# A change to a kernel

A Trainium2 kernel in Tile. Each change is traced through the code before it is run; then its result is given, and at the end why.

## The inputs

From the reference program:

~~~python
D_MODEL = 1024
BATCH = 1
SEQ = 256
DEPTH = 2
GRID_W = 64
CTX_LEN = 256
A_WIDTH = 512
A_GROUPS = 4
A_GROUP_DIM = A_WIDTH // A_GROUPS
A_CHUNK = 128
B_HEADS = 4
B_HEAD_DIM = 64
B_QK = B_HEADS * 2 * B_HEAD_DIM
B_V = B_HEADS * 2 * B_HEAD_DIM
Q_BLOCK = 128
ROPE_BASE = 10000.0
C_HEADS = 4
C_HEAD_DIM = 128
C_WIDTH = C_HEADS * C_HEAD_DIM
C_CONV = 3
GDN_CHUNK = 64
N_BRANCHES = 3
D_FF = 2816
FFN_CONV = 3
EPS = 1e-6
IN_SPLITS = (A_WIDTH, A_WIDTH, B_QK, B_QK, B_V, C_WIDTH, C_WIDTH, C_WIDTH, C_WIDTH,
             2 * C_HEADS, 2 * C_HEADS, N_BRANCHES * D_MODEL)
D_IN = sum(IN_SPLITS)
kernel_name = 'hybrid_gated_branch_diffusion_block'
~~~

The reference program's inputs, by name, type and shape:

~~~text
x: float32 [1, 256, 1024]
c: float32 [1, 1024]
ctx: float32 [1, 256, 1024]
c_ctx: float32 [1024]
w_mod: float32 [2, 1024, 6144]
b_mod: float32 [2, 6144]
norm1_g: float32 [2, 1024]
w_in: float32 [2, 1024, 7696]
sgu_norm_g: float32 [2, 4, 128]
sgu_w: float32 [2, 4, 128, 128]
sgu_b: float32 [2, 4, 128]
w_a_br: float32 [2, 512, 1024]
q_norm_g: float32 [2, 64]
k_norm_g: float32 [2, 64]
lambda_q1: float32 [2, 64]
lambda_k1: float32 [2, 64]
lambda_q2: float32 [2, 64]
lambda_k2: float32 [2, 64]
subln_g: float32 [2, 128]
w_b_br: float32 [2, 512, 1024]
conv_qkv_w: float32 [2, 3, 1536]
a_log: float32 [2, 2, 4]
dt_bias: float32 [2, 2, 4]
gdn_norm_g: float32 [2, 128]
w_c_br: float32 [2, 512, 1024]
w_o: float32 [2, 1024, 1024]
norm2_g: float32 [2, 1024]
w_up: float32 [2, 1024, 5632]
conv_ffn_w: float32 [2, 3, 5632]
w_down: float32 [2, 2816, 1024]
~~~

## The kernel

This version passes the check below. Parts that the changes do not touch are left out, as marked.

~~~python
import itertools
import math
from contextlib import ExitStack
import numpy as np
import concourse.bass as bass
import concourse.tile as tile
from concourse import mybir
F32 = mybir.dt.float32
F32R = mybir.dt.float32r
BF16 = mybir.dt.bfloat16
I32 = mybir.dt.int32
AF = mybir.ActivationFunctionType
ALU = mybir.AluOpType
AX = mybir.AxisListType
PSUM = bass.MemoryType.PSUM
L = 2
D = 1024
NT = 512
SEQ = 256
DFF = 2816
EPS = 1e-6
NEG = -30000.0
AHEAD = 300000
NFQ = 6
PO = {}
_o = 0
for _n, _w in (("bmod", 48), ("n1g", 8), ("n2g", 8), ("cq", 36), ("cf", 132), ("sg", 4), ("sub", 1), ("gn", 1),
               ("alog", 8), ("dtb", 8), ("qg", 64), ("kg", 64)):
    PO[_n] = (_o, _o + _w)
    _o += _w
NP = _o
NPP = PO["cq"][0]
CO = {}
# ... lines 34 to 38 left out
NCST = _o
NFIRST = CO["tri0"][0]
NKEEP = CO["mE"][0]
def shape_constants():
    c = np.zeros((128, NCST), np.float32)
    def put(name, a):
        s, e = CO[name]
        c[:, s:e] = np.asarray(a, np.float32).reshape(128, e - s)
# ... lines 47 to 69 left out
    put("eye4", np.tile(np.eye(32), (4, 1)))
# ... lines 71 to 74 left out
    col = (t % 64).astype(np.float32)[:, None] * inv
    cs, sn = np.zeros((SEQ, 2, 2, nf), np.float32), np.zeros((SEQ, 2, 2, nf), np.float32)
    for i, a in enumerate((row, col)):
        cs[:, i, 0] = cs[:, i, 1] = np.cos(a)
        sn[:, i, 0], sn[:, i, 1] = -np.sin(a), np.sin(a)
    put("cos", cs.reshape(2, 128, 64).transpose(1, 0, 2))
    put("sin", sn.reshape(2, 128, 64).transpose(1, 0, 2))
    return c
def host_layout(i):
# ... lines 84 to 92 left out
    def fm(a):
        l, k, m = a.shape
        return a.reshape(l, k // 128, 128, m // 128, 128).transpose(0, 3, 2, 1, 4)
# ... lines 96 to 108 left out
    def put(name, a):
        s, e = PO[name]
        pr[:, :, s:e] = a
    def cols(a):
        return a.reshape(L, -1, 128).transpose(0, 2, 1)
    def rep(a):
        return np.broadcast_to(a.reshape(L, 1, -1), (L, 128, a.reshape(L, -1).shape[1]))
# ... lines 116 to 121 left out
    put("sg", i["sgu_norm_g"].transpose(0, 2, 1))
    put("sub", i["subln_g"][:, :, None])
    put("gn", i["gdn_norm_g"][:, :, None])
    for name, key in (("alog", "a_log"), ("dtb", "dt_bias")):
# ... lines 126 to 135 left out
def body(tc, a, out, dbg=None):
    nc = tc.nc
    es = ExitStack()
    with es:
        _Kernel(tc, a, out, es, dbg).run()
class _Kernel:
    def __init__(self, tc, a, out, es, dbg):
        self._gt = (None, None)
        self.tc, self.nc, self.a, self.out, self.dbg = tc, tc.nc, a, out, dbg or {}
        pool = lambda n, b, **k: es.enter_context(tc.tile_pool(name=n, bufs=b, **k))
        self.cp = pool("cp", 1)
        self.wp = pool("wp", 2)
        self.hp = pool("hp", 1)
        self.sp = pool("sp", 1)
        self.tp = pool("tp", 3)
        self.dp = pool("dp", 1, space=bass.MemoryType.DRAM)
        self.ps = pool("ps", 1, space=PSUM)
    def dump(self, name, ap):
        if name in self.dbg:
            self.nc.sync.dma_start(out=self.dbg[name], in_=ap)
    def slot(self, i, name, shape, dt=F32):
        return self.sp.tile(shape, dt, tag=f"S{i}", name=name)
    def tmp(self, name, shape, dt=F32, tag="t2", bufs=None):
        return self.tp.tile(shape, dt, tag=tag, name=name, **({} if bufs is None else {"bufs": bufs}))
    def small(self, name, shape, tag=None, bufs=1):
        return self.cp.tile(shape, F32, tag=tag or name, name=name, bufs=bufs)
    BANKS = {"p": 2, "g": 3, "a": 2, "b": 1}
    def bank(self, tag, name):
        return self.ps.tile([128, 512], F32, tag=tag, name=name, bufs=self.BANKS[tag])
    def C(self, name):
        s, e = CO[name]
        return self.cst0[:, s:e] if e <= NFIRST else self.cst[:, s - NFIRST:e - NFIRST]
    def P(self, l, name, j=None, n=1):
        s, e = PO[name]
        par = self.part[:, l, :] if e <= NPP else self.par[l]
        off = 0 if e <= NPP else NPP
        if j is None:
            return par[:, s - off:e - off]
        return par[:, s - off + j:s - off + j + n]
    def tt(self, out, a, b, op):
        self.nc.vector.tensor_tensor(out=out, in0=a, in1=b, op=op)
    def mul(self, out, a, b):
        self.tt(out, a, b, ALU.mult)
    def add(self, out, a, b):
        self.tt(out, a, b, ALU.add)
    def sub(self, out, a, b):
        self.tt(out, a, b, ALU.subtract)
    def ts(self, out, a, s1, s2, op0, op1):
        self.nc.vector.tensor_scalar(out=out, in0=a, scalar1=s1, scalar2=s2, op0=op0, op1=op1)
    def stt(self, out, a, s, b, op0, op1):
        self.nc.vector.scalar_tensor_tensor(out=out, in0=a, scalar=s, in1=b, op0=op0, op1=op1)
    def act(self, out, a, f, scale=1.0, bias=0.0, **k):
        self.nc.scalar.activation(out, a, f, bias=bias, scale=scale, **k)
    def mm(self, out, lhsT, rhs, start=True, stop=True, **k):
        self.nc.tensor.matmul(out, lhsT, rhs, start=start, stop=stop, **k)
    def rsqrt(self, out, src, scale, bias, chain):
        nc = self.nc
        shape = list(out.shape)
        v, t = (self.cp.tile(shape, F32, tag="rsq" + n + chain, name="rsq" + n, bufs=1) for n in "vt")
        if isinstance(bias, float):
            self.ts(v, src, scale, bias, ALU.mult, ALU.add)
        else:
            self.stt(v, src, scale, bias, ALU.mult, ALU.add)
        nc.vector.tensor_scalar(out=t.bitcast(I32), in0=v.bitcast(I32), scalar1=1, scalar2=None,
                                op0=ALU.arith_shift_right)
        self.ts(out.bitcast(I32), t.bitcast(I32), -1.0, float(0x5F3759DF), ALU.mult, ALU.add)
        for _ in range(3):
            self.mul(t, out, out)
            self.stt(t, t, -0.5, v, ALU.mult, ALU.mult)
            self.stt(out, t, 1.5, out, ALU.add, ALU.mult)
    def split(self, hi, lo, src):
        self.act(hi, src, AF.Copy)
        self.sub(lo, src, hi.bitcast(F32))
    def wload(self, src, n):
        r = self.wp.tile([128, n], F32, tag="wr", name="wr", bufs=3)
        self.nc.sync.dma_start(out=r, in_=src)
        return r
    def wblock(self, src, n, step):
        hi, lo = [], []
        r = self.wload(src, n)
        for s in range(0, n, step):
            m = min(step, n - s)
            h = self.wp.tile([128, m], F32R, tag="wh", name="wh", bufs=4)
            o = self.wp.tile([128, m], F32R, tag="wl", name="wl", bufs=4)
            self.split(h, o, r[:, s:s + m])
            hi.append(h)
            lo.append(o)
        return hi, lo
    def mm3(self, ps, wh, wl, xh, xl, first, last):
        self.mm(ps, wh, xh, start=first, stop=False)
        self.mm(ps, wl, xh, start=False, stop=False)
        self.mm(ps, wh, xl, start=False, stop=last)
    def proj_fm(self, src, kt, xh, xl, c0, ps):
        wh, wl = self.wblock(src, kt * 128, 512)
        for k in range(kt):
            i, s = k // 4, slice(k % 4 * 128, k % 4 * 128 + 128)
            self.mm3(ps[:, :NT - c0], wh[i][:, s], wl[i][:, s], xh[:, k, c0:], xl[:, k, c0:], k == 0, k == kt - 1)
    def first_w(self, srcs, i):
        w = []
        for src in srcs:
            wh, wl = self.wblock(src[:, 4 * i:4 * i + 4].rearrange("p k m -> p (k m)"), 512, 512)
            w.append((wh[0], wl[0]))
        return w
    def proj_first(self, srcs, xh, xl, c0, pss):
        n = NT - c0
        for i in range(2):
            next(self.rest, None)
            for j0 in range(0, len(srcs), 4):
                js = range(j0, min(j0 + 4, len(srcs)))
                if i == 0 and j0 > 0:
                    next(self.rest, None)
                w = self.ahead or self.first_w([srcs[j] for j in js], i)
                self.ahead = None
                order = [(k, j) for k in range(4) for j in js]
                if i == 1:
                    order.sort(key=lambda t: t[1])
                for k, j in order:
                    s = slice(128 * k, 128 * k + 128)
                    kk = 4 * i + k
                    wh, wl = w[j - j0]
                    self.mm3(pss[j][:, :n], wh[:, s], wl[:, s], xh[:, kk, c0:], xl[:, kk, c0:], kk == 0, kk == 7)
    def run(self):
        nc = self.nc
        self.ahead = None
        xf, N = self.start()
        xsrc = self.a["xT"]
        for l in range(L):
            last = l == L - 1
            if l > 0:
                self.load_par(l)
            hh, hl = self.norm_end(N)
            c0 = 256 if last else 0
            xf, N = self.mixer(l, hh, hl, xsrc, c0)
            hh, hl = self.norm_end(N)
            N = self.ffn(l, hh, hl, xf, c0, self.mod(1, range(4), (9, 10)) if not last else iter(()))
            if not last:
                xsrc = self.dp.tile([128, 8, NT], F32, tag="xs", name="xs")
                for j in range(2):
                    nc.scalar.dma_start(out=xsrc[:, 4 * j:4 * j + 4], in_=xf.t[j])
        for j in range(2):
            nc.sync.dma_start(out=self.out[:, 4 * j:4 * j + 4], in_=xf.t[j][:, :, 256:512])
    def load_par(self, l, eng=None):
        self.par[l] = self.cp.tile([128, NP - NPP], F32, tag="par", name="par")
        (eng or self.nc.scalar).dma_start(out=self.par[l], in_=self.a["par"][:, l, NPP:])
    def start(self):
        nc = self.nc
        cT = self.cp.tile([128, 8, 2], F32, tag="cT", name="cT")
        nc.sync.dma_start(out=cT, in_=self.a["cT"])
        self.cst0 = self.cp.tile([128, NFIRST], F32, tag="cst0", name="cst0")
        nc.sync.dma_start(out=self.cst0, in_=self.a["cst"][:, :NFIRST])
        self.part = self.cp.tile([128, L, NPP], F32, tag="part", name="part")
        nc.sync.dma_start(out=self.part, in_=self.a["par"][:, :, :NPP])
        xf = self.load_x(self.a["xT"], nc.sync)
        self.par = {}
        self.sc = self.cp.tile([128, 8, 32], F32, tag="scond", name="scond")
        nc.vector.memset(self.sc, 0.0)
        self.act(self.sc[:, :, 0:2], cT, AF.Silu)
        self.modv = [self.small(f"modv{l}", [128, 48, 2]) for l in range(L)]
        self.nlam = {}
        order = [(g, kb) for g in (2, 0, 3, 1) for kb in range(2)]
        wm = {}
        for (g, kb), i in zip(order, (1, 2, 3, 6, 7, 8, 9, 10)):
            if g == 3 and kb == 0:
                self.ahead = self.first_w([self.a["wfm"][0, j] for j in range(4)], 0)
            wm[g, kb] = self.mod_load(0, g, kb, i)
        mods = itertools.islice(self.mod(0, (2, 0, 3, 1), (0,), "g", wm), 3, None, 4)
        N = self.norm_begin(0, 0, xf, 0, mods=mods)
        for k in range(8):
            self.norm_add(N, k)
        return xf, N
    def load_rest(self):
        nc = self.nc
        self.load_par(0, nc.sync)
        self.cst = self.cp.tile([128, NKEEP - NFIRST], F32, tag="cst", name="cst")
        nc.sync.dma_start(out=self.cst, in_=self.a["cst"][:, NFIRST:NKEEP])
        mk = self.tmp("mk", [128, 256])
        nc.sync.dma_start(out=mk, in_=self.a["cst"][:, NKEEP:])
        self.identb = self.cp.tile([128, 128], BF16, tag="identb", name="identb")
        nc.vector.tensor_copy(self.identb, self.C("ident"))
        self.maskb = self.cp.tile([128, 2, 128], BF16, tag="maskb", name="maskb")
        nc.vector.tensor_copy(self.maskb.rearrange("p a b -> p (a b)"), mk)
    def load_x(self, src, eng=None):
        t = [self.slot(4 + j, f"xf{j}", [128, 4, NT]) for j in range(2)]
        for j in range(2):
            (eng or self.nc.scalar).dma_start(out=t[j], in_=src[:, 4 * j:4 * j + 4])
        return _Two(t)
    def lam(self, l):
        nc = self.nc
        lt = self.tmp("lamt", [128, 256])
        nc.scalar.dma_start(out=lt, in_=self.a["lam"][l])
        v = lt.rearrange("p (a b d) -> p a b d", a=2, b=2)
        pr = self.tmp("lamp", [128, 2, 64])
        s = self.small("lams", [128, 2])
        self.mul(pr, v[:, :, 0], v[:, :, 1])
        nc.vector.tensor_reduce(out=s, in_=pr, axis=AX.X, op=ALU.add)
        self.act(s, s, AF.Exp)
        li = 0.8 - 0.6 * math.exp(-0.3 * l)
        t = self.nlam[l] = self.small("nlam", [128, 1])
        self.sub(t, s[:, 1:2], s[:, 0:1])
        nc.vector.tensor_scalar_add(t, t, -li)
    def mod_load(self, l, g, kb, slot):
        r = self.slot(slot, "wm", [128, 4, 512])
        self.nc.sync.dma_start(out=r, in_=self.a["wmod"][l, g, kb])
        return r
    def mod(self, l, groups, slots, tag="a", loaded=None):
        at = itertools.cycle(slots)
        for g in groups:
            pm = None
            for kb in range(2):
                r = self.mod_load(l, g, kb, next(at)) if loaded is None else loaded[g, kb]
                if pm is None:
                    pm = self.bank(tag, "pmod")
                for q in range(4):
                    self.mm(pm[32 * q:32 * q + 32, :], self.sc[:, 4 * kb + q, :], r[:, q, :], start=kb == 0, stop=kb == 1)
                if kb == 0:
                    yield
            m4 = self.tmp("m4", [128, 512])
            self.nc.vector.transpose(m4, pm)
            mv = m4.rearrange("p (j b r) -> p b j r", b=4, r=32)
            pc = self.bank("b", "pmc")
            for b in range(4):
                self.mm(pc[32 * b:32 * b + 32, 0:8], self.C("eye4"), mv[:, b, :, 0:2], tile_position=(0, 32 * b))
            self.add(self.modv[l][:, 4 * g:4 * g + 4, :], pc[:, 0:8].rearrange("p (j v) -> p j v", v=2),
                     self.P(l, "bmod", 4 * g, 4).unsqueeze(2).to_broadcast([128, 4, 2]))
            yield
    def norm_begin(self, l, n, xf, c0, slots=(), mods=None):
        N = dict(l=l, n=n, xf=xf, c0=c0, mods=mods, s=24 * n)
        N["xn"] = _Two([self.slot(i, "xn", [128, 4, NT]) for i in slots]) if slots else xf
        N["a1"] = self.small(f"a1_{l}{n}", [128, 8, 2])
        N["hh"] = self.hp.tile([128, 8, NT], F32R, tag="hh", name="hh")
        N["hl"] = self.hp.tile([128, 8, NT], F32R, tag="hl", name="hl")
        N["sum"] = self.tmp("sqs", [128, NT - c0], tag="go", bufs=4)
        if mods is None:
            self.norm_gain(N, 0, 8)
        return N
    def norm_gain(self, N, k0, k1):
        g = self.P(N["l"], "n2g" if N["n"] else "n1g", k0, k1 - k0).unsqueeze(2).to_broadcast([128, k1 - k0, 2])
        self.stt(N["a1"][:, k0:k1], self.modv[N["l"]][:, N["s"] + 8 + k0:N["s"] + 8 + k1, :], 1.0, g, ALU.add, ALU.mult)
    @staticmethod
    def halves(c0):
        return [(v, slice(256 * v, 256 * v + 256)) for v in range(c0 // 256, 2)]
    def norm_add(self, N, k):
        x, c0 = N["xf"], N["c0"]
        if k == 0:
            self.act(N["sum"], x[:, k, c0:], AF.Square)
        else:
            sq = self.tmp("sq", [128, NT - c0])
            self.act(sq, x[:, k, c0:], AF.Square)
            self.add(N["sum"], N["sum"], sq)
        if N["mods"] is None:
            for v, cs in self.halves(c0):
                self.nc.vector.tensor_scalar_mul(N["xn"][:, k, cs], x[:, k, cs], N["a1"][:, k, v:v + 1])
    def norm_end(self, N):
        c0, mods, hh, hl, xn, a1, s = (N[i] for i in ("c0", "mods", "hh", "hl", "xn", "a1", "s"))
        mv = self.modv[N["l"]]
        nt = (NT - c0) // 128
        halves = self.halves(c0)
        pss = self.bank("b", "pss")
        for t in range(nt):
            self.mm(pss[:, t:t + 1], N["sum"][:, t * 128:t * 128 + 128], self.C("ones")[:, 0:1])
        rs = self.small("rs", [128, 4], bufs=2)
        self.rsqrt(rs[:, :nt], pss[:, :nt], 1.0 / D, EPS, "n")
        pb = self.bank("a", "pb")
        for t in range(nt):
            self.mm(pb[:, 128 * t:128 * t + 128], rs[:, t:t + 1].to_broadcast([128, 128]), self.C("ident"))
        for k in range(8):
            if mods is None:
                self.mul(xn[:, k, c0:], xn[:, k, c0:], pb[:, :NT - c0])
                for v, cs in halves:
                    sh = mv[:, s + k, v:v + 1]
                    self.act(hh[:, k, cs], xn[:, k, cs], AF.Identity, bias=sh)
                    self.stt(hl[:, k, cs], xn[:, k, cs], sh, hh[:, k, cs].bitcast(F32), ALU.add, ALU.subtract)
        def rest():
            for k0 in (0, 4):
                for k in range(k0, k0 + 4):
                    self.mul(xn[:, k, c0:], xn[:, k, c0:], pb[:, :NT - c0])
                next(mods)
                self.norm_gain(N, k0, k0 + 4)
                for k in range(k0, k0 + 4):
                    for v, cs in halves:
                        sc, sh = a1[:, k, v:v + 1], mv[:, s + k, v:v + 1]
                        self.act(hh[:, k, cs], xn[:, k, cs], AF.Identity, scale=sc, bias=sh)
                        self.ts(xn[:, k, cs], xn[:, k, cs], sc, sh, ALU.mult, ALU.add)
                    self.sub(hl[:, k, c0:], xn[:, k, c0:], hh[:, k, c0:].bitcast(F32))
                yield
        self.rest = iter(()) if mods is None else rest()
        return hh, hl
    def mixer(self, l, hh, hl, xsrc, c0):
        self.l, self.hh, self.hl, self.c0 = l, hh, hl, c0
        g = self.gdn_begin()
        self.gdn_qv(g)
        self.gdn_beta(g)
        with self.tc.high_priority(offset=AHEAD):
            self.gdn_keys(g)
            U = self.gdn_solve(g)
        for _ in self.mod(l, range(4, 12), (5, 6, 7, 8, 9)):
            pass
        self.attn_project()
        with self.tc.high_priority(offset=AHEAD):
            self.gdn_intra(g)
            o = self.gdn_scan(g, U)
        ya = self.sgu()
        z = self.gdn_z()
        self.lam(l)
        yb = self.attn_core()
        yacc = self.branch(0, self.parts(ya, "ya", 4, 5), None, False)
        with self.tc.high_priority(offset=AHEAD):
            yc = self.gdn_out(o, z)
        yacc = self.branch(2, self.parts(yc, "yc", 4, 5), yacc, False)
        yh, yl = self.branch(1, self.parts(yb, "yb", 7, 8), yacc, True)
        xf = self.load_x(xsrc)
        N = self.norm_begin(l, 1, xf, c0, (6, 7))
        for m in range(8):
            p = self.bank("pg"[m % 2], "pwo")
            self.proj_fm(self.a["wo"][l, m], 8, _Two(yh), _Two(yl), c0, p)
            self.resid(l, 16, m, xf, p, c0, 0.5)
            self.norm_add(N, m)
        return xf, N
    def resid(self, l, s, m, xf, p, c0, scale):
        if self._gt[0] != (l, s):
            gt = self.small("gt", [128, 8, 2], bufs=2)
            self._gt = (l, s), gt
            self.nc.vector.tensor_scalar_mul(gt, self.modv[l][:, s:s + 8, :], scale)
        gt = self._gt[1]
        for v in range(c0 // 256, 2):
            cs = slice(256 * v, 256 * v + 256)
            ps = slice(256 * v - c0, 256 * v - c0 + 256)
            self.stt(xf[:, m, cs], p[:, ps], gt[:, m, v:v + 1], xf[:, m, cs], ALU.mult, ALU.add)
    def parts(self, y, name, s0, s1):
        h = self.slot(s0, name + "h", [128, 4, NT], F32R)
        lo = self.slot(s1, name + "l", [128, 4, NT], F32R)
        for k in range(4):
            self.split(h[:, k, self.c0:], lo[:, k, self.c0:], y[:, k, self.c0:])
        return h, lo
    def branch(self, i, y, acc, final):
        l, c0 = self.l, self.c0
        yh, yl = y
        n = NT - c0
        if acc is None:
            acc = [self.slot((6, 1)[j], f"yacc{j}", [128, 4, NT]) for j in range(2)]
        if final:
            oh = [self.slot((9, 3)[j], f"yoh{j}", [128, 4, NT], F32R) for j in range(2)]
            ol = [self.slot((2, 10)[j], f"yol{j}", [128, 4, NT], F32R) for j in range(2)]
        wb = None
        for m in range(8):
            pg = self.bank("p", "pg")
            self.proj_fm(self.a["wfm"][l, 20 + 8 * i + m], 8, self.hh, self.hl, c0, pg)
            sg = self.tmp("sg", [128, n])
            self.act(sg, pg[:, :n], AF.Tanh, scale=0.5)
            if m % 2 == 0:
                wb = self.wblock(self.a["wbr"][l, i, m // 2], 1024, 512)
            pb = self.bank("p", "pbr")
            for k in range(4):
                s = slice(k * 128, k * 128 + 128)
                self.mm3(pb[:, :n], wb[0][m % 2][:, s], wb[1][m % 2][:, s], yh[:, k, c0:], yl[:, k, c0:], k == 0, k == 3)
            dst = acc[m // 4][:, m % 4, c0:]
            if i == 0:
                self.stt(dst, sg, 1.0, pb[:, :n], ALU.add, ALU.mult)
            else:
                t = self.tmp("bt", [128, n])
                self.stt(t, sg, 1.0, pb[:, :n], ALU.add, ALU.mult)
                self.add(dst, dst, t)
            if final:
                self.split(oh[m // 4][:, m % 4, c0:], ol[m // 4][:, m % 4, c0:], dst)
        return (oh, ol) if final else acc
    def sgu(self):
        nc, l, c0 = self.nc, self.l, self.c0
        gu = self.slot(10, "gu", [128, 4, NT])
        for m in range(4):
            p = self.bank("p", "pu")
            self.proj_fm(self.a["wfm"][l, 16 + m], 8, self.hh, self.hl, c0, p)
            self.act(gu[:, m, c0:], p[:, :NT - c0], AF.Gelu_apprx_tanh)
        wb = self.tp.tile([128, 2, 4, 128], F32, tag="gS", name="sguwb", bufs=1)
        wT, bs = wb[:, 0], wb[:, 1]
        nc.scalar.dma_start(out=wT, in_=self.a["sguw"][l])
        nc.scalar.dma_start(out=bs, in_=self.a["sgub"][l].rearrange("p (g i) -> p g i", g=4))
        def use(gr, t0, p):
            gv = self.tmp("gv", [128, 2, 2, 128])
            self.act(gv, p.rearrange("p (t g c) -> p t g c", t=2, g=2), AF.Gelu_apprx_tanh)
            sq = self.tmp("gsq", [128, 2, 2, 128])
            self.act(sq, gv, AF.Square)
            ss = self.small("gss", [128, 2, 2], bufs=2)
            nc.vector.tensor_reduce(out=ss, in_=sq, axis=AX.X, op=ALU.add)
            self.rsqrt(ss, ss, 1.0 / 128, EPS, "s")
            self.mul(gv, gv, ss.unsqueeze(3).to_broadcast([128, 2, 2, 128]))
            pm = self.bank("g", "pmix")
            pv = pm.rearrange("p (g t i) -> p g t i", g=2, t=2)
            for t in range(2):
                for g in range(2):
                    self.mm(pv[:, g, t], gv[:, t, g, :], wT[:, 2 * gr + g, :])
            for g in range(2):
                G = 2 * gr + g
                mx = self.tmp("mx", [128, 2, 128])
                self.stt(mx, pv[:, g], self.P(l, "sg", G), bs[:, G].unsqueeze(1).to_broadcast([128, 2, 128]),
                         ALU.mult, ALU.add)
                d = gu[:, G, t0 * 128:t0 * 128 + 256].rearrange("p (t i) -> p t i", t=2)
                self.mul(d, d, mx)
        for gr in range(2):
            self.proj_tm(6 + gr, c0, lambda t0, p, gr=gr: use(gr, t0, p))
        self.dump(f"ya{l}", gu)
        return gu
    def proj_tm(self, g, c0, use):
        pairs = range(c0 // 256, 2)
        pt = {i: self.bank("p", f"ptm{i}") for i in pairs}
        for kb in range(2):
            wh, wl = self.wblock(self.a["wtm"][self.l, g, kb].rearrange("p k m -> p (k m)"), 1024, 512)
            for i in pairs:
                for tt in range(2):
                    o = pt[i][:, 256 * tt:256 * tt + 256]
                    xs = slice((2 * i + tt) * 128, (2 * i + tt) * 128 + 128)
                    for kk in range(4):
                        k = kb * 4 + kk
                        j, ws = kk // 2, slice(kk % 2 * 256, kk % 2 * 256 + 256)
                        f = k == 0 and tt == 0
                        self.mm(o, self.hh[:, k, xs], wh[j][:, ws], start=f, stop=False, skip_group_check=True)
                        self.mm(o, self.hl[:, k, xs], wh[j][:, ws], start=False, stop=False, skip_group_check=True)
                        self.mm(o, self.hh[:, k, xs], wl[j][:, ws], start=False, stop=k == 7, skip_group_check=True)
        for i in pairs:
            use(2 * i, pt[i])
    def attn_project(self):
        nc, l, c0 = self.nc, self.l, self.c0
        tabs = {}
        for nm in ("q", "k"):
            g = self.P(l, nm + "g")
            ct = self.small(f"ct{nm}", [128, 2, 64])
            st = self.small(f"st{nm}", [128, 2, 64])
            self.mul(ct, self.C("cos").rearrange("p (t d) -> p t d", t=2), g.unsqueeze(1).to_broadcast([128, 2, 64]))
            gs = g.rearrange("p (a b f) -> p a b f", a=2, b=2)[:, :, ::-1, :]
            for t in range(2):
                self.mul(st[:, t].rearrange("p (a b f) -> p a b f", a=2, b=2),
                         self.C("sin")[:, 64 * t:64 * t + 64].rearrange("p (a b f) -> p a b f", a=2, b=2), gs)
            tabs[nm] = (g, ct, st)
        qT = self.slot(7, "qhT", [128, 4, NT])
        kT = self.slot(8, "akT", [128, 4, NT])
        vB = self.slot(9, "vB", [128, 4, 512])
        self.aq, self.ak, self.av = qT, kT, vB
        self.qscale = self.small("qscale", [128, 4, 8])
        def use_qk(nm, dstT, gr):
            g, ct, st = tabs[nm]
            def use(t0, p):
                p8 = self.tmp("axq", [128, 2, 4, 64], tag="ta", bufs=3)
                self.act(p8, p.rearrange("p (t h d) -> p t h d", t=2, d=64), AF.Copy)
                sq = self.tmp("asq", [128, 2, 4, 64], tag="ta", bufs=3)
                self.act(sq, p8, AF.Square)
                ss = self.small("qkss", [128, 2, 4], bufs=2)
                nc.vector.tensor_reduce(out=ss, in_=sq, axis=AX.X, op=ALU.add)
                rs = self.small("qkrs", [128, 2, 4], bufs=2)
                self.rsqrt(rs, ss, 1.0 / 64, EPS, "q")
                xc = self.tmp("axc", [128, 2, 4, 64], tag="ta", bufs=3)
                if t0 == 0:
                    self.mul(xc, p8, g.unsqueeze(1).unsqueeze(1).to_broadcast([128, 2, 4, 64]))
                else:
                    xs = sq
                    self.mul(xc, p8, ct.unsqueeze(2).to_broadcast([128, 2, 4, 64]))
                    p5 = p8.rearrange("p t h (a b f) -> p t h a b f", a=2, b=2, f=16)
                    x5 = xs.rearrange("p t h (a b f) -> p t h a b f", a=2, b=2)
                    s5 = st.rearrange("p t (a b f) -> p t a b f", a=2, b=2)
                    for t in range(2):
                        for b in range(2):
                            self.mul(x5[:, t, :, :, b, :], p5[:, t, :, :, 1 - b, :],
                                     s5[:, t, :, b, :].unsqueeze(1).to_broadcast([128, 4, 2, 16]))
                    self.add(xc, xc, xs)
                if nm == "k":
                    self.mul(xc, xc, rs.unsqueeze(3).to_broadcast([128, 2, 4, 64]))
                else:
                    nc.vector.tensor_scalar_mul(self.qscale[:, t0:t0 + 2, 4 * gr:4 * gr + 4], rs, 0.125)
                pt = self.bank("a", "pqkT")
                pv = pt.rearrange("p (h t) -> p h t", h=2)
                for h in range(2):
                    for t in range(2):
                        nc.tensor.transpose(pv[:, h, 128 * t:128 * t + 128],
                                            xc[:, t, 2 * h:2 * h + 2, :].rearrange("p m d -> p (m d)"),
                                            self.C("ident"))
                self.act(dstT[:, 2 * gr:2 * gr + 2, 128 * t0:128 * t0 + 256], pv, AF.Copy)
            return use
        for gr in range(2):
            self.proj_tm(gr, 0, use_qk("k", kT, gr))
        for gr in range(2):
            self.proj_tm(2 + gr, 0, lambda t0, p, gr=gr: self.act(
                vB[:, t0:t0 + 2, 256 * gr:256 * gr + 256], p.rearrange("p (t c) -> p t c", t=2), AF.Copy))
        for gr in range(2):
            self.proj_tm(4 + gr, c0, use_qk("q", qT, gr))
    def attn_core(self):
        nc, l, c0 = self.nc, self.l, self.c0
        yb = self.slot(2, "yb", [128, 4, NT])
        gain = self.small("subg", [128, 1], bufs=2)
        li = 0.8 - 0.6 * math.exp(-0.3 * l)
        nc.vector.tensor_scalar_mul(gain, self.P(l, "sub"), 1.0 - li)
        for t in range(c0 // 128, 4):
            nk = 256 if t < 2 else 512
# ... lines 626 to 629 left out
            for h in range(4):
                pr = self.tp.tile([128, 2, 512], F32, tag="p4", name="pr", bufs=2)
# ... lines 632 to 635 left out
                for m in range(2):
# ... lines 637 to 640 left out
                    pss.append(p)
                self.stt(mx, mx, -1.0, qs, ALU.mult, ALU.mult)
                for m in range(2):
                    self.act(pr[:, m, :nk], pss[m][:, :nk], AF.Exp, scale=qs[:, m:m + 1], bias=mx[:, m:m + 1],
                             accum_out=sm[:, m:m + 1])
                w = self.small("w1", [128, 1], bufs=3)
                nc.vector.reciprocal(w, sm[:, 1:2])
                self.stt(w, w, sm[:, 0:1], self.nlam[l], ALU.mult, ALU.mult)
                nc.vector.tensor_copy(s0[:, h:h + 1], sm[:, 0:1])
                at = pr[:, 1, :nk]
                self.stt(at, pr[:, 1, :nk], w, pr[:, 0, :nk], ALU.mult, ALU.add)
                pT = self.bank("g", "paT")
                for j in range(nq):
# ... lines 654 to 669 left out
            self.act(yb[:, :, 128 * t:128 * t + 128], pT.rearrange("p (h t) -> p h t", h=4), AF.Copy,
                     scale=gain)
        self.dump(f"yb{l}", yb)
        return yb
    @staticmethod
    def cols(ap, t):
        v = ap.rearrange("p (c t) -> p c t", t=64)
        s = 4 * (t // 2)
        return v[:, s:s + 4:3, :] if t % 2 == 0 else v[:, s + 1:s + 3, :]
    def to_tiles(self, dst, src, c0, f):
        d = dst[:, c0:].rearrange("p (s c t) -> p s c t", c=4, t=64)
        v = src.rearrange("p (s c t) -> p s c t", c=4, t=64)
        self.act(d[:, :, 0:2], v[:, :, 0:4:3], f)
        self.act(d[:, :, 2:4], v[:, :, 1:3], f)
    def conv3(self, p, l, name, j, nt, dst, c0):
        w = [self.P(l, name, i * nt + j) for i in range(3)]
        n = NT - c0
        self.act(dst, p[:, :n], AF.Copy, scale=w[1])
        d = dst.rearrange("p (s t) -> p s t", t=SEQ)
        q = p[:, :n].rearrange("p (s t) -> p s t", t=SEQ)
        self.stt(d[:, :, 1:], q[:, :, :SEQ - 1], w[0], d[:, :, 1:], ALU.mult, ALU.add)
        self.stt(d[:, :, :SEQ - 1], q[:, :, 1:], w[2], d[:, :, :SEQ - 1], ALU.mult, ALU.add)
    def gdn_conv(self, j, dst, cc, ssp, p=None):
        l = self.l
        if p is None:
            p = self.bank("p", "pqkv")
            self.proj_fm(self.a["wfm"][l, j], 8, self.hh, self.hl, cc, p)
        t = self.tmp("cv", [128, NT - cc])
        self.conv3(p, l, "cq", j, 12, t, cc)
# ... lines 699 to 706 left out
    def gdn_begin(self):
# ... lines 708 to 712 left out
        pk = [self.bank("pag"[j // 2], "pqkv") for j in range(nf)]
        self.proj_first([self.a["wfm"][l, j] for j in range(nf)], self.hh, self.hl, 0, pk)
        if l == 0:
            self.load_rest()
# ... lines 717 to 723 left out
        l, c0 = self.l, self.c0
# ... lines 725 to 736 left out
    def gdn_beta(self, g):
# ... lines 738 to 740 left out
        wh = self.wp.tile([128, 128], F32R, tag="wh", name="wh", bufs=4)
        wl = self.wp.tile([128, 128], F32R, tag="wl", name="wl", bufs=4)
        self.split(wh, wl, wr)
        for k in range(8):
            s = slice(k * 16, k * 16 + 16)
            self.mm3(pba[:16, :], wh[:, s], wl[:, s], self.hh[:, k, :], self.hl[:, k, :], k == 0, k == 7)
        ba = self.tmp("ba", [128, NT])
        self.to_tiles(ba[:16, :], pba[:16, :], 0, AF.Copy)
# ... lines 749 to 753 left out
    def gdn_keys(self, g):
# ... lines 755 to 763 left out
        A = self.slot(3, "A", [128, 64, 4, 8])
        Ax = A.rearrange("p f t (y h) -> p t y h f", y=2)
        g.update(ktok=ktok, khT=khT, A=A)
        for t in range(4):
# ... lines 768 to 771 left out
            X = self.decay_rows(g, t)
# ... lines 773 to 778 left out
            self.add(e[:, 0], pv[:, 0], gp[:, 0])
            self.sub(e[:, 1], gp[:, 1], pv[:, 1])
            self.act(e, e, AF.Exp)
            pk = self.bank("g", "pgram")
            KK = pk[:, 0:256].rearrange("p (h f) -> p h f", h=4)
# ... lines 784 to 789 left out
    def mask(self, w):
        return self.maskb[:, w].rearrange("p (y f) -> p y f", y=2).unsqueeze(2).to_broadcast([128, 2, 4, 64])
    def decay_rows(self, g, t):
        X = self.tmp("Xe", [128, 2, 4, 64], tag="tg", bufs=4)
        self.mul(X, g["g"][:, t].rearrange("p (y h) -> p y h", y=2).unsqueeze(3).to_broadcast([128, 2, 4, 64]),
                 self.C("triS").rearrange("p (y f) -> p y f", y=2).unsqueeze(2).to_broadcast([128, 2, 4, 64]))
        return X
    def gdn_intra(self, g):
        nc, l, c0 = self.nc, self.l, self.c0
# ... lines 799 to 802 left out
        for t in range(4):
# ... lines 804 to 809 left out
            X = self.decay_rows(g, t)
# ... lines 811 to 813 left out
            e = self.tmp("E", [128, 2, 4, 64], tag="tg", bufs=4)
            self.sub(e, pe.rearrange("p (y h f) -> p y h f", y=2, h=4),
                     g["G"][:, t].rearrange("p (y h) -> p y h", y=2).unsqueeze(3).to_broadcast([128, 2, 4, 64]))
            self.act(e, e, AF.Exp)
            pk = self.bank("g", "pgram")
            QK = pk[:, 0:256].rearrange("p (h f) -> p h f", h=4)
# ... lines 820 to 824 left out
    def gdn_gates(self, pbt):
# ... lines 826 to 839 left out
        self.act(e, z, AF.Abs)
        self.act(e, e, AF.Exp, scale=-1.0)
        nc.vector.tensor_scalar_add(w, e, 1.0)
        self.act(sp, w, AF.Ln)
        nc.vector.tensor_scalar_add(d, w, -1.0)
        self.sub(d, e, d)
        nc.vector.reciprocal(w, w)
        self.mul(d, d, w)
        self.add(sp, sp, d)
        self.stt(sp, z, 0.0, sp, ALU.max, ALU.add)
        lnb, g, nega = sm("lnb"), sm("g"), self.small("g_nega", [128, 8])
        nc.vector.tensor_scalar_mul(lnb, sp[:, 0], -1.0)
# ... lines 852 to 866 left out
        G = G4[:, 0]
        eG, tail, gts = sm("eG"), sm("tail"), self.small("g_gts", [128, 2, 4, 8])
        self.act(eG, G, AF.Exp)
        self.sub(tail, G4[:, 1], G)
        self.act(tail, tail, AF.Exp)
        self.act(gts, G4[:, 2:4], AF.Exp)
# ... lines 873 to 875 left out
        self.mul(r1, r1, isf)
        self.sub(r2, beta, r1)
        nc.vector.tensor_scalar_add(r1, r1, 1.0)
        nc.vector.tensor_scalar_mul(neG, eG, -1.0)
        self.mul(gp, G, isf)
        self.stt(gp, gp, 2.0, G, ALU.mult, ALU.subtract)
        self.add(gp, gp, lnb)
        self.mul(tail, tail, r2)
        return dict(g=g, G=G, eG=eG, r1=r1, r2=r2, neG=neG, gp=gp, tail=tail, gts=gts)
    def gdn_scan(self, g, U):
        nc, l, c0 = self.nc, self.l, self.c0
        S = self.tp.tile([128, 2, 4, 128], F32, tag="gS", name="gS", bufs=1)
        res = []
        for s in range(2):
            out_s = c0 == 0 or s == 1
            o = {}
            for step in range(4):
                y = step // 2
                P = step if y == 0 else 3 - step
# ... lines 895 to 897 left out
            for P in range(2):
# ... lines 899 to 901 left out
                ss = self.small("goss", [128, 4], bufs=2)
                sc = self.small("gosc", [128, 4], bufs=2)
                nc.vector.tensor_reduce(out=ss, in_=sq, axis=AX.X, op=ALU.add)
                nc.vector.tensor_scalar_mul(sc, g["rq"][:, t], 128.0 ** -0.5)
                self.mul(ss, ss, sc)
                self.mul(ss, ss, sc)
                self.rsqrt(ss, ss, 1.0 / 128, EPS, "g")
                self.mul(ss, ss, sc)
                self.mul(ot, ot, ss.unsqueeze(2).to_broadcast([128, 4, 128]))
                res.append((t, ot))
        return res
    def gdn_solve(self, g):
        nc, l, A = self.nc, self.l, g["A"]
        X = self.tp.tile([128, 32, 32], F32, tag="t4a", name="sX", bufs=1)
# ... lines 916 to 920 left out
        Lm = self.tp.tile([128, 32, 32], F32, tag="t4b", name="sL", bufs=1)
        T = self.tp.tile([128, 1024], F32, tag="t4c", name="sT", bufs=1)
# ... lines 923 to 925 left out
        for j in range(31):
            n, m = 31 - j, j + 1
            tv = T[:, :n * m].rearrange("p (n m) -> p n m", m=m)
            self.mul(tv, X[:, j, j + 1:32].unsqueeze(2).to_broadcast([128, n, m]),
                     Lm[:, j, 0:m].unsqueeze(1).to_broadcast([128, n, m]))
            self.sub(Lm[:, j + 1:, :m], Lm[:, j + 1:, :m], tv)
        LC = self.tp.tile([128, 32, 32], F32, tag="t4a", name="sLC", bufs=1)
        nc.vector.transpose(LC.rearrange("p i t -> p (i t)"), Lf)
        Lt = self.tp.tile([128, 32, 32], F32, tag="t4c", name="sLt", bufs=1)
        nc.vector.tensor_copy(Lt, Lm.rearrange("p i c -> p c i"))
        LR = self.tp.tile([128, 32, 32], F32, tag="t4b", name="sLR", bufs=1)
        nc.vector.transpose(LR.rearrange("p i t -> p (i t)"), Lt.rearrange("p c i -> p (c i)"))
        Z = self.tp.tile([128, 32, 32], F32, tag="t4c", name="sZ", bufs=1)
        Af = A.rearrange("p f t y -> p f (t y)")
        for hb in range(2):
# ... lines 941 to 947 left out
            for a in range(2):
                r = slice(64 * a, 64 * a + 32)
                self.act(Z[r, 16 * hb:16 * hb + 16].rearrange("p a b -> p (a b)"), pz[r, :], AF.Copy, scale=-1.0)
        U = self.slot(3, "U", [128, 4, 2, 4, 64])
        LCv = LC.rearrange("p i (t y h) -> p t y h i", t=4, y=2)
# ... lines 953 to 985 left out
    def gdn_step(self, q, U, S, t, y, first, out_s, o, P):
# ... lines 987 to 989 left out
        R = [slice(0, 64), slice(64, 128)]
# ... lines 991 to 993 left out
        if not first:
# ... lines 995 to 999 left out
            for h in range(4):
                self.stt(rhs[:, h], pk[:, 128 * h:128 * h + 128], q["neG"][:, t, 4 * y + h:4 * y + h + 1], vtok[:, t, h],
                         ALU.mult, ALU.add)
        V = self.bank("g", "pV")
        for h in range(4):
# ... lines 1005 to 1007 left out
        vn = self.tp.tile([128, 2, 4, 128], F32, tag="t4" + "abc"[(2 * t + y) % 3], name="vn", bufs=1)
        self.mul(vn[:, 1], V4, b128("tail"))
        if out_s:
# ... lines 1011 to 1022 left out
            if P not in o:
                o[P] = self.tp.tile([128, 4, 128], F32, tag="go", name="go", bufs=4)
# ... lines 1025 to 1034 left out
        for a in range(2):
# ... lines 1036 to 1041 left out
            else:
                for h in range(4):
                    self.stt(S[:, d, h], S[:, d, h], q["gts"][:, a, t, 4 * y + h:4 * y + h + 1],
                             pS[:, 128 * h:128 * h + 128], ALU.mult, ALU.add)
    def gdn_z(self):
        l, c0 = self.l, self.c0
        z = self.slot(3, "z", [128, 4, NT])
        for m in range(4):
            p = self.bank("p", "pj")
            self.proj_fm(self.a["wfm"][l, 12 + m], 8, self.hh, self.hl, c0, p)
            self.act(z[:, m, c0:], p[:, :NT - c0], AF.Silu)
        return z
    def gdn_out(self, outs, z):
        nc, l = self.nc, self.l
        for t, ot in outs:
            p = self.bank("b", "pgT")
            for h in range(4):
                nc.tensor.transpose(p[:, 128 * h:128 * h + 128], ot[:, h, :], self.C("ident"))
            pv = p.rearrange("p (h a t) -> p h a t", h=4, a=2)
            for h in range(4):
                zc = self.cols(z[:, h, :], t)
                self.stt(zc, pv[:, h], self.P(l, "gn"), zc, ALU.mult, ALU.mult)
        self.dump(f"yc{l}", z)
        return z
    def ffn(self, l, hh, hl, xf, c0, mods):
        nc = self.nc
        n = NT - c0
        for hf in range(2):
            fh, fl = [], []
            for jj in range(11):
                j = hf * 11 + jj
                cv = []
                if j == 0:
                    ms = (0, 22, 1, 23)
                    first = {m: self.bank("pg"[m >= 22], "pup") for m in ms}
                    self.proj_first([self.a["wup"][l, m] for m in ms], hh, hl, c0,
                                    [first[m] for m in ms])
                for m in (j, 22 + j):
                    if m in first:
                        p = first[m]
                    else:
                        p = self.bank("pg"[m >= 22], "pup")
                        self.proj_fm(self.a["wup"][l, m], 8, hh, hl, c0, p)
                    t = self.tmp("fcv", [128, n], tag="ta", bufs=3)
                    self.conv3(p, l, "cf", m, 44, t, c0)
                    cv.append(t)
                    next(mods, None)
                self.act(cv[0], cv[0], AF.Silu)
                self.mul(cv[0], cv[0], cv[1])
# ... lines 1091 to 1094 left out
            if hf == 1 and l + 1 < L:
                N = self.norm_begin(l + 1, 0, xf, 0, (9, 10))
            for m in range(8):
                p = self.bank("pg"[m % 2], "pdn")
                for k0, kn in ((0, 8), (8, 3)):
                    wh, wl = self.wblock(self.a["wdn"][l, hf, m][:, k0:k0 + kn].rearrange("p k m -> p (k m)"),
                                         kn * 128, 512)
                    for k in range(kn):
                        i, s = k // 4, slice(k % 4 * 128, k % 4 * 128 + 128)
                        kk = k0 + k
                        self.mm3(p[:, :n], wh[i][:, s], wl[i][:, s], fh[kk // 4][:, kk % 4, :n], fl[kk // 4][:, kk % 4, :n],
                                 kk == 0, kk == 10)
# ... lines 1107 to 1109 left out
            if hf == 0:
                for _ in mods:
                    pass
        return N if l + 1 < L else None
class _Two:
    def __init__(self, tiles):
        self.t = tiles
    def __getitem__(self, key):
        p, k, c = key
        return self.t[k // 4][p, k % 4, c]
def kernel(**inputs):
# ... lines 1121 to 1125 left out
    for n, v in lay.items():
        arrays[f"in_{n}_dram"] = v
        aps[n] = nc.dram_tensor(f"in_{n}_dram", v.shape, mybir.dt.from_np(v.dtype), kind="ExternalInput").ap()
    out = nc.dram_tensor("out_0_dram", (128, 8, SEQ), F32, kind="ExternalOutput").ap()
# ... lines 1130 to 1135 left out
~~~

## The check

Each version is built for the chip and then run in the instruction-level simulator with its race detector on. The run must end, and the outputs must be finite and agree with the reference within bounds. A version can fail by a data race, a semaphore race, a deadlock, NaN or inf, wrong values, a read of memory that it has not written, or a refusal by the build. The simulator fills memory that was never written with NaN and refuses most reads of bytes that still belong to an earlier tile. Tile gives a tile its slot at its first write; tiles of one tag take their slots in the order in which the code first writes them, while other ready work may be reordered; a deadlock over slots is found when the kernel is built.

## Change 1, to the kernel above

~~~diff
--- before.py
+++ after.py
@@ -406,17 +406,25 @@
                     self.act(hh[:, k, cs], xn[:, k, cs], AF.Identity, bias=sh)
                     self.stt(hl[:, k, cs], xn[:, k, cs], sh, hh[:, k, cs].bitcast(F32), ALU.add, ALU.subtract)
         def rest():
-            for k0 in (0, 4):
-                for k in range(k0, k0 + 4):
-                    self.mul(xn[:, k, c0:], xn[:, k, c0:], pb[:, :NT - c0])
-                next(mods)
-                self.norm_gain(N, k0, k0 + 4)
-                for k in range(k0, k0 + 4):
-                    for v, cs in halves:
-                        sc, sh = a1[:, k, v:v + 1], mv[:, s + k, v:v + 1]
-                        self.act(hh[:, k, cs], xn[:, k, cs], AF.Identity, scale=sc, bias=sh)
-                        self.ts(xn[:, k, cs], xn[:, k, cs], sc, sh, ALU.mult, ALU.add)
-                    self.sub(hl[:, k, c0:], xn[:, k, c0:], hh[:, k, c0:].bitcast(F32))
+            for k in range(4):
+                self.mul(xn[:, k, c0:], xn[:, k, c0:], pb[:, :NT - c0])
+            next(mods)
+            self.norm_gain(N, 0, 4)
+            for k in range(4):
+                for v, cs in halves:
+                    sc, sh = a1[:, k, v:v + 1], mv[:, s + k, v:v + 1]
+                    self.act(hh[:, k, cs], xn[:, k, cs], AF.Identity, scale=sc, bias=sh)
+                    self.ts(xn[:, k, cs], xn[:, k, cs], sc, sh, ALU.mult, ALU.add)
+                self.sub(hl[:, k, c0:], xn[:, k, c0:], hh[:, k, c0:].bitcast(F32))
+            yield
+            next(mods)
+            self.norm_gain(N, 4, 8)
+            for k in range(4, 8):
+                for v, cs in halves:
+                    self.stt(xn[:, k, cs], xn[:, k, cs], a1[:, k, v:v + 1], pb[:, cs], ALU.mult, ALU.mult)
+                    sh = mv[:, s + k, v:v + 1]
+                    self.act(hh[:, k, cs], xn[:, k, cs], AF.Identity, bias=sh)
+                    self.stt(hl[:, k, cs], xn[:, k, cs], sh, hh[:, k, cs].bitcast(F32), ALU.add, ALU.subtract)
                 yield
         self.rest = iter(()) if mods is None else rest()
         return hh, hl
~~~

### Trace

**Step 1. The diff, one hunk, inside `rest()` of `norm_end`.**
- The loop `for k0 in (0, 4)` is unrolled. The first half (k = 0..3) keeps its instructions and its `yield`.
- In the second half (k = 4..7), `next(mods)` and `norm_gain(N, 4, 8)` now come first. The `mul` by `pb` and the scale by `a1` are fused into one `stt` on `xn` (slot S5) that reads `pb` (PSUM tag "a", 2 banks). The `act` loses its `scale`, and `hl` is written by an `stt`.
- The second `yield` is indented inside `for k in range(4, 8)`.
- No tile, tag or shape is added.

**Step 2. When does `rest()` run?**
`self.rest = iter(()) if mods is None else rest()`. Only `start` passes `mods`, with `norm_begin(0, 0, xf, 0, mods=mods)`. So it runs once, with l = 0, c0 = 0, s = 0, `xn` = `xf` (`slots=()`) and halves (0, 0:256), (1, 256:512). The generator is advanced only by `next(self.rest, None)` in `proj_first`, which `gdn_begin` calls.

**Step 3. Where does the second `yield` sit?**
In the old code, `yield` at 16 spaces was inside `for k0`, giving one yield per half. In the new code the unchanged context line stays at 16 spaces. `for k in range(4, 8):` stands at 12 spaces and `for v, cs in halves:` at 16, so the `yield` fires once per k. The calls trace:
- call 1: k = 0..3 complete;
- call 2: `next(mods)`, the gain for 4..8, then k = 4 only;
- call 3: k = 5; call 4: k = 6; call 5: k = 7.

Before the change, call 2 produced all of k = 4..7.

**Step 4. How many calls does `proj_first` make?**
There is one call at the top of each `i` in `range(2)`, and one more for each `j0 > 0` when `i == 0`. The value of `nf` is in the lines of `gdn_begin` that are left out. The printed `"pag"[j // 2]` limits j // 2 to at most 2, so nf ≤ 6, which agrees with `NFQ = 6`.

With nf = 6, `range(0, 6, 4)` gives j0 = 0, 4:
- i = 0, top: call 1. j0 = 0 runs kk = 0..3 for j = 0..3.
- i = 0, j0 = 4: call 2 writes `hh[:, 4]` and `hl[:, 4]`. Matmuls kk = 0..3 follow for j = 4, 5.
- i = 1, top: call 3 writes `hh[:, 5]` and `hl[:, 5]`.
- i = 1, j0 = 0: the order is sorted by j, so j = 0 runs kk = 4, 5, 6, 7.

With nf ≤ 4 there are two calls and only k = 4 is written. With nf = 5 or 6 there are three. In every case at most k = 4 and 5 exist when i = 1 begins its matmuls.

**Step 5. Who writes `hh[:, 6]` before it is read?**
At i = 1, j = 0, k = 2, `kk = 4 * i + k` = 6. The call `self.mm3(pss[j][:, :n], wh[:, s], wl[:, s], xh[:, kk, c0:], xl[:, kk, c0:], ...)` reads `hh[:, 6, 0:512]` and `hl[:, 6, 0:512]`.

The writers of `hh` are these:
- the loop `for k in range(8): if mods is None:` in `norm_end`, which is skipped because `mods` is set;
- `rest()`, which is suspended after k = 5.

`hh` and `hl` are the first tiles of tags "hh" and "hl" in the pool `hp`, made in `norm_begin` from `start`. Their slots are given at the first write, at k = 0. Columns 6 and 7 are 512 × 4 B = 2 KiB per partition each, and they have no writer. The matmul therefore reads bytes that were never written under that name.

**Step 6. Is the generator drained later?**
After `proj_first` returns, the printed code of `mixer` never touches `self.rest`. The next `norm_end` replaces it with `iter(())`. A drain in the left-out lines of `gdn_begin` or `gdn_qv` would be traced after the reads at kk = 6 and 7. Tile would order it after those reads as a write-after-read, and the first read would remain unwritten. All later users of `self.hh` in layer 0 (`proj_fm`, `proj_tm`, `gdn_beta`) read k = 6 and 7 too.

**Step 7. Is the fused arithmetic right where it runs?**
The old result was `hh = xn·rs·a1 + sh`. The new `stt` computes (xn · a1) · pb, the `act` adds `sh`, and `hl = (xn + sh) − hh`. These are the same values up to rounding. The old code indexed `pb[:, :NT - c0]`, and with c0 = 0 the slice `pb[:, cs]` addresses the same columns. `a1[:, 4:8]` is written by `norm_gain(N, 4, 8)` just ahead of the loop, so the scalar exists before use.

**Step 8. Are the operands legal?**
The Trainium skill, page "PSUM — Partial Sum Buffer", allows a VectorE instruction at most one tensor input from PSUM. The first `stt` has `xn` in SBUF, `pb` in PSUM and an fp32 pointer scalar in SBUF, so that rule is met. The second `stt` has two SBUF inputs and a pointer scalar, all starting at partition 0, so they share a quadrant. Consecutive VectorE instructions on `xn[:, k, cs]` are read-after-write on one tile, and Tile tracks them.

**Step 9. Does the later read of `pb` hold up tag "a"?**
`islice(..., 3, None, 4)` counts four yields per two groups. The first `next(mods)` traces g = 2 and 0, and the second traces g = 3 and 1. These use banks "g" (`pmod`) and "b" (`pmc`), not "a", and they do not depend on `pb`.

Tag "a" has 2 banks. `pb` takes one, and `pk[2]` and `pk[3]` need both. `pk[3]` is first written at i = 0, j0 = 0, so it must wait for the release of `pb`, which follows the last read of `pb`. In the old code that read was the `mul` for k = 7, traced in call 2, also after the first write of `pk[3]`, and it depended only on `xn` and `pb`.

Now the last read is the `stt` for k = 5. It needs `a1[:, 5]`, hence `modv` of group 3, hence matmuls `pmod` on tag "g". For nf = 6 the trace order on "g" is pmod2, pmod0, pmod3, pmod1, `pk[4]`, `pk[5]`, with 3 banks. Each `pmod` is freed by its transpose and needs only loaded weights and `sc`. None of them waits on `pk[3]`. Tile may place these ready matmuls while `pk[3]` waits for a slot, so no cycle over slots forms from the printed lines. A build-time deadlock remains a small possibility.

**Step 10. Forecast.**
The fault of steps 3 to 5 is certain on every schedule. `hh[:, 6:8]` and `hl[:, 6:8]` are read by the first projection with no earlier writer. The build should pass, since the tiles have slots and step 9 shows no cycle. The first event in the run should be the matmul at kk = 6 reading unwritten memory. NaN would follow downstream only if that read were let through. A read of unwritten memory is forecast.

Verdict before the run: it reads memory that it has not written, or goes out of bounds (chance of passing: 2 in 100).

### Result

The version read memory that it had not written, or went out of bounds.

~~~text
RuntimeError: Attempt to read data for sbuf tensor hh_131 (id: 35) accessed memory that's uninitialized
~~~

## Trying a fix

Steps 3 to 5 found this fault. The message's `hh_131` is the `hh` tile whose columns 6 and 7 lack a writer when `proj_first` reads them at i = 1. A repair must complete k = 4..7 in one resumption, so only the second `yield` moves out of the loop.

~~~diff
--- before.py
+++ after.py
@@ -426,5 +426,5 @@
                     self.act(hh[:, k, cs], xn[:, k, cs], AF.Identity, bias=sh)
                     self.stt(hl[:, k, cs], xn[:, k, cs], sh, hh[:, k, cs].bitcast(F32), ALU.add, ALU.subtract)
-                yield
+            yield
         self.rest = iter(()) if mods is None else rest()
         return hh, hl
~~~

The second resumption now writes all of `hh[:, 4:8]` and `hl[:, 4:8]` before any matmul at kk = 4..7. The fused arithmetic stays. The remaining risk is tag "a": `pk[3]` waits for the last read of `pb`, now at k = 7, which needs group 3 of `mod`. Those matmuls use tags "g" and "b" and loaded weights, so they can be placed ahead of `pk[3]`. A pass is likely. Chance of passing: 90 in 100.

The patched version passed the check.

The pass bears out the forecast: with the `yield` back at the outer level, one resumption writes `hh[:, 4:8]` and `hl[:, 4:8]`, and the build found no deadlock over tag "a" with the last read of `pb` at k = 7. The patch cures the fault and keeps the fused `stt`; it gives up only the pause after each k. The try's "must complete k = 4..7 in one resumption" is too strict: it is enough that all four slices are written before the first matmul that reads them, and with nf of 5 or 6 two resumptions come before i = 1 that could share them. The patched version was not run on a chip.

## Why change 1 failed

The rule comes from the code and the message: every slice of `hh` must be written before a matmul reads it. The same `yield` line stood in the original kernel, where it belonged to `for k0 in (0, 4)`, and the second call wrote k = 4..7. A chip would be harmed too (not run): the code never computes those slices, so the projections would use stale SBUF bytes.

The trace in hindsight. Steps 3 to 5 decided it. Step 5's conclusion holds for every nf: its list of writers is right, and slices 6 and 7 have no writer. Three details need nf of 5 or 6: step 5's "suspended after k = 5", step 9's last read of `pb` at k = 5, and step 10's "first event" at kk = 6. For nf ≤ 4 the generator stops after k = 4 and the first unwritten read is kk = 5; nf itself rested on left-out lines of `gdn_begin`. Step 6 is too wide in saying that a drain in the left-out lines of `gdn_begin` "would be traced after the reads": lines 708 to 712 come before the call to `proj_first`. The failed run shows that the generator was not drained there.

Step 9's claim that `pk[3]` must wait for the release of `pb` holds for nf ≥ 4, which agrees with the four weight blocks that `start` puts in `self.ahead`. Step 9 assumed how Tile places ready matmuls; the failing version reached the simulator, so its build found no deadlock. In the patched version the last read of `pb` is at k = 7, and that version built and passed. It keeps the fused `stt`, which bears out steps 7 and 8 in the simulator.

To carry over. When a loop inside a generator that emits instructions is unrolled, check which block each `yield` now belongs to. Then count the consumer's `next` calls against the slices it reads afterwards.
